# A change to a kernel

A Trainium2 kernel in raw Bass. Each change is traced through the code before it is run; then its result is given, and at the end why.

## The inputs

From the reference program:

~~~python
D_MODEL = 2048
BATCH = 1
SEQ = 512
DEPTH = 1
PLE_DIM = 256
D_CONV = D_MODEL // 2
CONV_K = 3
D_REC = D_MODEL // 2
HG_HEAD_DIM = 128
HG_HEADS = D_REC // HG_HEAD_DIM
HG_VDIM = D_REC // HG_HEADS
CHUNK = 64
EPS = 1e-6
LB_FLOOR = 1e-30
IN_SPLITS = [D_CONV, D_CONV, D_CONV, D_CONV,
             D_REC, D_REC, D_REC, D_REC,
             D_MODEL, D_MODEL]
IN_COLS = sum(IN_SPLITS)
ATTN_WIDTH = D_MODEL // 2
HEAD_DIM_ATTN = 128
N_HEADS_ATTN = ATTN_WIDTH // HEAD_DIM_ATTN
DILATION_PATTERNS = ((128, 1), (512, 4), (2048, 16))
RET_WIDTH = D_MODEL // 2
N_HEADS_RET = 4
RET_V_DIM = RET_WIDTH // N_HEADS_RET
RET_QK_DIM = RET_V_DIM // 2
RET_CHUNK = 128
MIX_WIDTH = ATTN_WIDTH + RET_WIDTH
IN_SPLIT_SIZES = (ATTN_WIDTH, ATTN_WIDTH, ATTN_WIDTH, ATTN_WIDTH,
                  N_HEADS_RET * RET_QK_DIM, N_HEADS_RET * RET_QK_DIM, RET_WIDTH, RET_WIDTH)
IN_PROJ_WIDTH = sum(IN_SPLIT_SIZES)
NORM_EPS = 1e-6
MASK_VALUE = -1e30
_drawn_inputs = setup_inputs
def setup_inputs(seed=0):
    out = dict(first_inputs(seed))
    for name, value in second_inputs(seed + 1).items():
        if name != "x":
            out[name + "_2"] = value
    return out
def setup_inputs(seed=0):
    import zlib
    import numpy as np
    out = dict(_drawn_inputs(seed))
    spreads = {}
    factors = {'norm_mix_g': 3.964,
     'hg_norm_g': 8.0,
     'ple_norm_g': 8.0,
     'final_norm_g': 2.703,
     'norm_gain_2': 8.0,
     'b_ada_2': 3.572,
     'final_gain_2': 2.844}
    for name, (base, spread) in spreads.items():
        noise = np.random.default_rng([zlib.crc32(name.encode()), seed]).standard_normal(out[name].shape)
        drawn = base * np.exp(spread * noise) if base else spread * noise
        out[name] = __import__('jax').numpy.asarray(drawn.astype(out[name].dtype))
    for name, factor in factors.items():
        out[name] = (out[name] * factor).astype(out[name].dtype)
    return out
~~~

## The kernel

This version passes the check below. Parts that the changes do not touch are left out, as marked.

~~~python
from collections import deque
import numpy as np
import concourse.bass as bass
from concourse import mybir
F32 = mybir.dt.float32
F32R = mybir.dt.float32r
F16 = mybir.dt.float16
U16 = mybir.dt.uint16
ALU = mybir.AluOpType
ACT = mybir.ActivationFunctionType
S = 512
D = 2048
EPS = 1e-6
# ... lines 14 to 24 left out
for _n, _w in [("mix_g", 16), ("conv", 24), ("lb", 8), ("hg_g", 8), ("ple_g", 16), ("fin_g", 16),
# ... lines 26 to 29 left out
class Signal:
    def __init__(self, nc, name, by=1):
        self.sem, self.by, self.n, self.at = nc.alloc_semaphore(name), by, 0, {}
    def step(self, *events):
        self.n += self.by
        for e in events:
            assert e not in self.at, e
            self.at[e] = self.n
        return self.by
# ... lines 39 to 41 left out
    def wait_ge(self, signal, value):
        if self.met.get(signal, 0) < value:
            self.e.wait_ge(signal.sem, value)
            self.met[signal] = value
# ... lines 46 to 150 left out
HALF = [slice(0, 256), slice(256, 512)]
# ... lines 152 to 162 left out
def build(nc, xT, pT, vec, logits, cst, masks, ident, w_in, w_a, w_b, w_o, w_gate, w_proj,
# ... lines 164 to 166 left out
    T, A, V, G, Y = (Engine(e) for e in (nc.tensor, nc.scalar, nc.vector, nc.gpsimd, nc.sync))
    base = 16512
    def sb(name, shape, dt, at):
        return nc.alloc_sbuf_tensor_at(name, [128] + shape, dt, offset=base + at)
    RAW = sb("RAW", [NRAW, 2, 512], F32, 0)
    WH = sb("WH", [NSPL, 2, 512], F32R, 16384)
    WL = sb("WL", [NSPL, 2, 512], F32R, 28672)
# ... lines 174 to 180 stand in the diff
    MOD = sb("MOD", [48], F32, C0 + 3072 + 4 * NVEC)
    SM = sb("SM", [96], F32, C0 + 3264 + 4 * NVEC)
    LOGI = sb("LOGI", [8], F32, C0 + 3648 + 4 * NVEC)
    W0 = C0 + 3680 + 4 * NVEC
    def vcol(name, j):
        a, w = VEC[name]
        assert j < w
        return VV[:, a + j:a + j + 1]
# ... lines 189 to 191 left out
    bank = [nc.alloc_psum_tensor(f"bank{i}", [128, 512], F32) for i in range(8)]
    dense = Signal(nc, "dense_matmuls")
    side = Signal(nc, "side_matmuls")
# ... lines 195 to 213 left out
    def take(n, low, high):
        got = [b for b in age if shared[0] or low <= b < high][:n]
# ... lines 216 to 219 left out
    def special_bank(key, by, event):
        b = take(1, NDENSE, 8)[0]
        banks[key] = b
        was, held[b] = held[b], (by, event)
        return bank[b], was
# ... lines 225 to 227 left out
    def pe_dense(name, xh, xl, ready, swap=False, kmap=None, fed=False, cols=slice(0, 512)):
# ... lines 229 to 234 left out
        for k in range(nk):
# ... lines 236 to 243 left out
            for q, i, parts in work:
# ... lines 245 to 253 left out
                for j in parts:
# ... lines 255 to 265 left out
                    ins = nc.tensor.matmul(bank[b][:, cols], l, r[:, cols], start=first, stop=final)
                    done = [(name, i)] * (j == 2 and q == nk - 1)
                    done += [("unit", n)] * (j == 2 and k % 2 == 1 and (q, i) == work[-1][:2])
                    if done:
                        ins.then_inc(dense.sem, dense.step(*done))
# ... lines 271 to 274 left out
    def act_dense(name, feed=None, ahead=2):
        for k in range(NK[name]):
            n = FIRST[name] + k // 2
            while made["hi"] < hi_upto(n, k):
                m = made["hi"]
                made["hi"] += 1
                if m == 0:
                    yield from feed.upto(1)
                    A.wait_ge(ld["w0"], (yield ld["w0"], 0))
                    nc.scalar.copy(WH[:, 0, 0], RAW[:, 0, 0]).then_inc(hi.sem, hi.step("first"))
                    A.wait_ge(raw[0], (yield raw[0], 0))
                    nc.scalar.copy(WH[:, 0, 1], RAW[:, 0, 1]).then_inc(hi.sem, hi.step(0))
# ... lines 287 to 290 left out
                nc.scalar.copy(WH[:, m % NSPL], RAW[:, m % NRAW]).then_inc(hi.sem, hi.step(m))
# ... lines 292 to 296 left out
    def dve_dense(name, feed=None, ahead=2):
        for k in range(NK[name]):
            n = FIRST[name] + k // 2
            while made["lo"] < lo_upto(n, k):
                m = made["lo"]
                made["lo"] += 1
                if m == 0:
                    yield from feed.upto(1)
                    for k2, event in ((0, "first"), (1, 0)):
                        V.wait_ge(hi, (yield hi, event))
                        nc.vector.tensor_tensor(WL[:, 0, k2], RAW[:, 0, k2], WH[:, 0, k2].bitcast(F32), ALU.subtract
                                                ).then_inc(lo.sem, lo.step(event))
# ... lines 309 to 312 left out
                nc.vector.tensor_tensor(WL[:, m % NSPL], RAW[:, m % NRAW], WH[:, m % NSPL].bitcast(F32),
                                        ALU.subtract).then_inc(lo.sem, lo.step(m))
# ... lines 315 to 328 left out
    def sp_dense(name):
        for k in range(NK[name]):
            n = FIRST[name] + k // 2
            while made["load"] < load_upto(n, k):
# ... lines 333 to 341 stand in the diff
        nc.scalar.activation(y, m, ACT.Ln).then_inc(act.sem, act.step((key, "ln")))
        A.wait_ge(act, (yield act, (key, "ln")))
        nc.scalar.activation(y, y, ACT.Exp, scale=-0.5).then_inc(act.sem, act.step((key, "y")))
    def rsqrt_dve(key, scale, m, y, t, eps=EPS):
        V.wait_ge(side, (yield side, (key, "sum")))
        nc.vector.tensor_scalar(m, bank[banks[key]][:, :], scale, eps, ALU.mult, ALU.add
# ... lines 348 to 360 left out
    SC = sb("SC", [5, 512], F32, 73728 + 11 * 2048)
# ... lines 362 to 370 left out
    VN = sb("VN", [4, 512], F32, W0 + 24576)
    O = sb("O", [8, 512], F32, W0 + 32768)
    YA = sb("YA", [8, 512], F32, W0 + 49152)
    CGB = sb("CGB", [4, 514], F32, W0 + 65536)
# ... lines 375 to 380 stand in the diff
    CH = [slice(128 * c, 128 * c + 128) for c in range(4)]
    def feed_raw_act():
        A.wait_ge(ld["vec"], (yield ld["vec"], 0))
        for k in range(16):
            A.wait_ge(xload[k], (yield xload[k], 0))
            nc.scalar.activation(XH1[:, k], X0[:, k], ACT.Copy, scale=vcol("mix_g", k)
                                 ).then_inc(xhi.sem, xhi.step(("raw", k)))
            for j in range(max(k - 2, 0) if k < 11 else k - 1, 16 if k == 15 else k if k > 9 else k - 1):
                if j > 4:
                    A.wait_ge(dve, (yield dve, ("acc0", j - 4)))
                nc.scalar.activation(SC[:, SQ_AT[j % 4] if j else 2], X0[:, j], ACT.Square
# ... lines 392 to 401 left out
    def feed_raw_dve():
        V.wait_ge(ld["vec"], (yield ld["vec"], 0))
        for k in range(16):
            V.wait_ge(xhi, (yield xhi, ("raw", k)))
            nc.vector.scalar_tensor_tensor(
                out=XL1[:, k], in0=X0[:, k], scalar=vcol("mix_g", k), in1=XH1[:, k].bitcast(F32),
                op0=ALU.mult, op1=ALU.subtract).then_inc(xlo.sem, xlo.step(("raw", k)))
            for j in range(k - 2, 16 if k == 15 else k - 1):
                if j > 0:
# ... lines 411 to 413 left out
                    nc.vector.tensor_tensor(SC[:, 2], SC[:, 2], SC[:, SQ_AT[j % 4]], ALU.add
                                            ).then_inc(dve.sem, dve.step(("acc0", j)))
            yield
    def feed_h_act():
        for k in range(16):
            A.wait_ge(dve, (yield dve, ("nrm", k)))
            nc.scalar.activation(XH[:, k], X0[:, k], ACT.Copy, scale=vcol("mix_g", k)
                                 ).then_inc(xhi.sem, xhi.step(("h", k)))
            yield
    def feed_h_dve():
        for k in range(17):
# ... lines 425 to 430 left out
            if k > 0:
                V.wait_ge(xhi, (yield xhi, ("h", k - 1)))
                nc.vector.scalar_tensor_tensor(
                    out=XL[:, k - 1], in0=X0[:, k - 1], scalar=vcol("mix_g", k - 1),
                    in1=XH[:, k - 1].bitcast(F32), op0=ALU.mult, op1=ALU.subtract
# ... lines 436 to 454 left out
    def norm0_pe():
# ... lines 456 to 459 left out
        T.wait_ge(dve, (yield dve, "ones"))
        ones_sum(b, SC[:, 2], ("r0", "sum"))
# ... lines 462 to 469 left out
    def bound_dve():
        V.wait_ge(ld["vec"], (yield ld["vec"], 0))
        nc.vector.tensor_tensor(T8, vall("lb"), vall("lb"), ALU.subtract).then_inc(dve.sem, dve.step("lb0"))
# ... lines 473 to 477 left out
        nc.vector.tensor_tensor(LBV, T8, T8, ALU.subtract).then_inc(dve.sem, dve.step("lb3"))
# ... lines 479 to 490 left out
    FU = [EE[:, 0], EE[:, 1], XX[:, 0], XX[:, 1]]
# ... lines 492 to 547 left out
    def forget_dve(half):
# ... lines 549 to 555 left out
        for i in range(4):
            V.wait_ge(dense, (yield dense, (("fl", half), i)))
            src = bank[banks["fl", half][i]][:, :]
            if half:
                nc.vector.tensor_copy(LF[:, i], src).then_inc(ev_d.sem, ev_d.step((("fl", half), i)))
            else:
                nc.vector.tensor_tensor(LF[:, i], src, R0[:, :], ALU.mult
# ... lines 563 to 572 left out
        for i in range(4):
            V.wait_ge(act, (yield act, ("f_ln", half, i)))
            nc.vector.scalar_tensor_tensor(out=FT[i], in0=LF[:, i], scalar=0.0, in1=FT[i], op0=ALU.min,
                                           op1=ALU.subtract).then_inc(dve.sem, dve.step(("f_ls", half, i)))
# ... lines 577 to 590 left out
    def hgrn_pe(i, hh):
# ... lines 592 to 599 left out
        def diagonal():
# ... lines 601 to 603 left out
            for n in range(8):
                y = 64 * (n % 2)
                t = slice(64 * n, 64 * n + 64)
                ins = nc.tensor.matmul(b[y:y + 64, t], kk[:, t], q[:, t], start=True, stop=True, tile_position=(0, y))
            ins.then_inc(side.sem, side.step(("prod", hh, 0)))
        def within_halves(lev):
# ... lines 610 to 612 left out
            for n in range(8):
                y = 64 * (n % 2)
                t = XX[:, lev % 3, 64 * n:64 * n + 64]
                ins = nc.tensor.matmul(b[y:y + 64, 32 * n:32 * n + 32].rearrange("p (n x) -> p n x", x=h), t,
                                       late(t, lev), start=True, stop=True, tile_position=(0, y))
            ins.then_inc(side.sem, side.step(("prod", hh, lev)))
        def across_halves():
            b = yield from product_bank(7)
            T.wait_ge(dve, (yield dve, ("xl", hh, 7)))
            for c in range(4):
                ins = nc.tensor.matmul(b[0:64, 64 * c:64 * c + 64], XX[:, 1, 128 * c:128 * c + 64],
                                       XX[:, 1, 128 * c + 64:128 * c + 128], start=True, stop=True,
                                       tile_position=(0, 0))
            ins.then_inc(side.sem, side.step(("prod", hh, 7)))
        def across_chunks():
# ... lines 628 to 631 left out
            nc.tensor.matmul(b[:, CH[1]], XX[:, 2, CH[2]], XX[:, 2, CH[3]], start=True, stop=True
                             ).then_inc(side.sem, side.step(("prod", hh, 8)))
# ... lines 634 to 636 left out
            nc.tensor.matmul(b[:, end], XX[:, 0, CH[1]], XX[:, 0, end], start=True, stop=True
                             ).then_inc(side.sem, side.step(("prod", hh, 9)))
# ... lines 639 to 657 left out
        b2, was = special_bank(("hn", hh), dve, (("hn", hh), "m"))
# ... lines 659 to 663 left out
        for c in range(4):
            ins = nc.tensor.matmul(b[:, 128 * c:512], VN[:, c, 128 * i:128 * i + 128], AT[:, 640 * c:512 * c + 512],
                                   start=c == 0, stop=c == 3)
# ... lines 667 to 674 stand in the diff
        half = hh // 4
        lf, r = LF[:, i], RR[:, :]
        def take(lev):
            A.wait_ge(side, (yield side, ("prod", hh, lev)))
            b = bank[banks["prod", hh, lev]]
            if hh:
                A.wait_ge(side, (yield side, ("av", hh - 1)))
            else:
                A.wait_ge(pool, (yield pool, "at0"))
            if lev == 8:
                nc.scalar.copy(AT[:, 128:256], b[:, 0:128]).then_inc(act.sem, act.step())
                nc.scalar.copy(AT[:, 1408:1536], b[:, 128:256]).then_inc(act.sem, act.step(("take", hh, 8)))
            else:
                av = AT[:, 0:1024].rearrange("p (c t) -> p c t", c=2)[:, :, 256:512]
                nc.scalar.copy(av, b[:, :].rearrange("p (c t) -> p c t", c=2)
                               ).then_inc(act.sem, act.step(("take", hh, 9)))
        for lev in range(1, 10):
            h = 1 << (lev - 1)
            E = EE[:, lev % 2]
# ... lines 694 to 704 left out
            elif lev == 1:
                A.wait_ge(dve, (yield dve, (("hn", hh - 1), "r")))
            else:
                A.wait_ge(side, (yield side, (("hn", hh - 1), "sum")))
# ... lines 709 to 714 left out
            nc.scalar.activation(vw(E)[:, :, :h], vw(r)[:, :, :h], ACT.Exp
                                 ).then_inc(act.sem, act.step(("low", hh, lev)))
# ... lines 717 to 719 left out
        yield from take(9)
        yield
# ... lines 722 to 727 stand in the diff
        yield
    def hgrn_dve(i, hh):
        half = hh // 4
        lf, kk, q, r = LF[:, i], KK[:, i], Q[:, i], RR[:, :]
        def take(lev):
            b = bank[banks["prod", hh, lev]]
            if lev == 0:
                at, src = ATD, b[:, :].rearrange("p (c t) -> p c t", c=4)
                msk = MASK[:, 0].unsqueeze(1).broadcast_to([128, 4, 128])
                V.wait_ge(ld["msk"], (yield ld["msk"], 0))
                if hh:
                    V.wait_ge(side, (yield side, ("av", hh - 1)))
                else:
                    V.wait_ge(pool, (yield pool, "at0"))
            else:
                h = 1 << (lev - 1)
                at = ATD.rearrange("p c (n x) -> p c n x", x=2 * h)[:, :, :, h:]
                src = b[:, 0:256].rearrange("p (c n x) -> p c n x", c=4, x=h)
                msk = late(MASK[:, lev], lev).unsqueeze(1).broadcast_to([128, 4, 64 // h, h])
                V.wait_ge(dve, (yield dve, ("take", hh, lev - 1)))
            V.wait_ge(side, (yield side, ("prod", hh, lev)))
            nc.vector.copy_predicated(at, msk, src).then_inc(dve.sem, dve.step(("take", hh, lev)))
        for lev in range(1, 10):
            h, u = 1 << (lev - 1), lev % 2
            E, X = EE[:, u], XX[:, lev % 3]
# ... lines 753 to 757 left out
            if lev > 3:
                V.wait_ge(side, (yield side, ("prod", hh, lev - 3)))
# ... lines 760 to 763 left out
            V.wait_ge(act, (yield act, ("low", hh, lev)))
# ... lines 765 to 778 left out
                yield from take(lev - 3)
                yield from take(lev - 2)
            yield
# ... lines 782 to 787 stand in the diff
        nc.vector.scalar_tensor_tensor(
            out=O[:, hh], in0=bank[banks["av", hh]][:, :], scalar=vcol("hg_g", hh), in1=XX[:, 1],
            op0=ALU.mult, op1=ALU.mult).then_inc(dve.sem, dve.step(("o", hh)))
# ... lines 791 to 798 left out
    SGT = sb("SGT", [512], F32, C0 + 1024)
    def conv_dve(half):
        for i in range(4):
            j = 4 * half + i
            V.wait_ge(ev_d, (yield ev_d, (("xa", half), i)))
            nc.vector.tensor_scalar(YA[:, j], CGB[:, i, 0:512], vcol("conv", j), None, ALU.mult
                                    ).then_inc(dve.sem, dve.step(("conv0", j)))
            V.wait_ge(dve, (yield dve, ("conv0", j)))
            nc.vector.scalar_tensor_tensor(out=YA[:, j], in0=CGB[:, i, 1:513], scalar=vcol("conv", 8 + j),
# ... lines 808 to 811 left out
            nc.vector.scalar_tensor_tensor(out=YA[:, j], in0=CGB[:, i, 2:514], scalar=vcol("conv", 16 + j),
# ... lines 813 to 816 left out
    def silu_act(name, tmp):
        for i in range(4):
# ... lines 819 to 824 left out
            nc.scalar.activation(TMP[:, i % 2], bank[banks[name][i]][:, :], ACT.Sigmoid
                                 ).then_inc(act.sem, act.step(("silu", name, i)))
    def silu_dve(name, dst, ready):
        for i in range(4):
            V.wait_ge(act, (yield act, ("silu", name, i)))
            nc.vector.tensor_tensor(TMP[:, i % 2], TMP[:, i % 2], bank[banks[name][i]][:, :], ALU.mult
# ... lines 831 to 836 left out
    def split_act(tag, dst, src, made_by, gone=None):
        for k in range(len(made_by)):
# ... lines 839 to 841 left out
            nc.scalar.copy(dst[:, k], src[:, k]).then_inc(xhi.sem, xhi.step((tag, k)))
            yield
    def split_dve(tag, dst, src, high, n):
        for k in range(n):
            V.wait_ge(xhi, (yield xhi, (tag, k)))
            nc.vector.tensor_tensor(dst[:, k], src[:, k], high[:, k].bitcast(F32), ALU.subtract
# ... lines 848 to 912 left out
    XT = sb("XT", [16, 512], F32, W0 + 49152)
    X1 = sb("X1", [16, 512], F32, W0)
    PH = sb("PH", [2, 512], F32R, W0 + 32768)
# ... lines 916 to 921 stand in the diff
    WG = sb("WG", [5, 128], F32, W0 + 49152)
    R1, R12 = NN[:, 1], NN[:, 3]
    GG = SM[:, 64:80]
# ... lines 925 to 930 left out
    def feed_g_act():
        for k in range(16):
            A.wait_ge(dve, (yield dve, ("gn", k)))
            A.wait_ge(dense, (yield dense, (("wo", 3), 3)))
            nc.scalar.activation(XH[:, k], GT[:, k % 4], ACT.Copy, scale=vcol("ple_g", k)
                                 ).then_inc(xhi.sem, xhi.step(("g", k)))
            yield
    def feed_g_dve():
        for k in range(17):
            if k < 16:
                V.wait_ge(dve, (yield dve, ("r_ple", "r")))
                if k < 4:
                    V.wait_ge(side, (yield side, ("r_ple", "sum")))
# ... lines 944 to 948 left out
            if k > 0:
                V.wait_ge(xhi, (yield xhi, ("g", k - 1)))
                nc.vector.scalar_tensor_tensor(
                    out=XL[:, k - 1], in0=GT[:, (k - 1) % 4], scalar=vcol("ple_g", k - 1),
                    in1=XH[:, k - 1].bitcast(F32), op0=ALU.mult, op1=ALU.subtract
# ... lines 954 to 963 left out
    def feed_h2_dve():
        for k in range(17):
# ... lines 966 to 977 left out
            if k > 0:
                V.wait_ge(xhi, (yield xhi, ("h2", k - 1)))
                nc.vector.scalar_tensor_tensor(
                    out=XL[:, k - 1], in0=GT[:, (k - 1) % 4], scalar=MOD[:, k - 1:k],
                    in1=XH[:, k - 1].bitcast(F32), op0=ALU.add, op1=ALU.subtract
# ... lines 983 to 990 left out
    def spill_dve():
        V.wait_ge(dve, (yield dve, ("r_1", "r")))
        V.wait_ge(pool, (yield pool, ("acc2", 11)))
        for k in range(16):
            V.wait_ge(dve, (yield dve, ("h2n", min(k + 1, 15))))
            nc.vector.scalar_tensor_tensor(out=X1[:, k], in0=X1[:, k], scalar=vcol("fin_g", k), in1=R1,
# ... lines 997 to 1011 left out
    PT = sb("PT", [4, 512], F32, W0 + 65536)
    PP = sb("PP", [2, 512], F32, W0 + 73728)
    TB = sb("TB", [TOEP], F32, W0 + 77824)
    TN = sb("TN", [4, 512], F32, W0 + 81408)
    CT = sb("CT", [2, TOEP], F16, W0 + 89600)
# ... lines 1017 to 1022 stand in the diff
        for c in range(4):
            if c == 0:
# ... lines 1025 to 1029 left out
            nc.tensor.matmul(b[:, :], YY[:, 9 + 2 * r, 128 * c:128 * c + 128], YY[:, 8 + 2 * r],
                             start=True, stop=True).then_inc(side.sem, side.step(("rs", r, c)))
            yield
        for u in range(2):
# ... lines 1034 to 1039 left out
            for c in range(4):
                ins = nc.tensor.matmul(b[:, :], V2[:, c, 256 * r + 128 * u:256 * r + 128 * u + 128], PT[:, c],
                                       start=c == 0, stop=c == 3)
                if c == 3:
                    ins.then_inc(side.sem, side.step(("rv", r, u)))
            yield
# ... lines 1046 to 1053 stand in the diff
    def retention_act(r, left):
        A.wait_ge(ld["cst"], (yield ld["cst"], 0))
        A.wait_ge(dve, (yield dve, "lg"))
# ... lines 1057 to 1066 left out
        for u in range(2):
            A.wait_ge(side, (yield side, ("rv", r, u)))
            nc.scalar.copy(YY[:, 8 + 2 * r + u], bank[banks["rv", r, u]][:, :]
                           ).then_inc(act.sem, act.step(("ry", r, u)))
            A.wait_ge(act, (yield act, ("ry", r, u)))
            A.wait_ge(dve, (yield dve, ("rtb", r)))
            nc.scalar.activation(TN[:, u], YY[:, 8 + 2 * r + u], ACT.Square
# ... lines 1074 to 1079 stand in the diff
        yield
    def retention_dve(r, left):
        V.wait_ge(act, (yield act, ("rex", r)))
# ... lines 1083 to 1088 left out
        for c in range(4):
            yield
            V.wait_ge(side, (yield side, ("rs", r, c)))
            V.wait_ge(dve, (yield dve, ("rtb", r)))
            if r:
                V.wait_ge(side, (yield side, ("rv", r - 1, 1)))
            nc.vector.tensor_tensor(PT[:, c], bank[banks["rs", r, c]][:, :],
                                    TB[:, 384 - 128 * c:896 - 128 * c], ALU.mult
                                    ).then_inc(dve.sem, dve.step(("rp", r, c)))
        yield
        yield
# ... lines 1100 to 1105 stand in the diff
        V.wait_ge(dve, (yield dve, (("rn", r), "r")))
        for u in range(2):
            nc.vector.tensor_tensor(YY[:, 8 + 2 * r + u], YY[:, 8 + 2 * r + u], TN[:, 3], ALU.mult
# ... lines 1109 to 1112 left out
    def attention_pe(h, K, Vt, left):
        half, j = h // 4, h % 4
        def scores(i):
# ... lines 1116 to 1119 left out
            nc.tensor.matmul(b[:, :], YY[:, h, 128 * i:128 * i + 128], K[:, j], start=True, stop=True
                             ).then_inc(side.sem, side.step(("as", h, i)))
# ... lines 1122 to 1124 left out
        for i in range(4):
# ... lines 1126 to 1132 left out
            for c in range(4):
                ins = nc.tensor.transpose(b[:, 128 * c:128 * c + 128], PP[:, i % 2, 128 * c:128 * c + 128],
                                          IDN[:, :])
                if c == 3:
                    ins.then_inc(side.sem, side.step(("at", h, i)))
# ... lines 1138 to 1143 left out
        for c in range(4):
            ins = nc.tensor.matmul(b[:, :], Vt[:, c, 128 * j:128 * j + 128], PT[:, c], start=c == 0, stop=c == 3)
            if c == 3:
                ins.then_inc(side.sem, side.step(("ao", h)))
# ... lines 1148 to 1150 left out
    def attention_act(h, left):
# ... lines 1152 to 1160 left out
        for i in range(4):
# ... lines 1162 to 1166 left out
            A.wait_ge(side, (yield side, ("at", h, i)))
            if h:
                A.wait_ge(side, (yield side, ("ao", h - 1)))
            else:
                A.wait_ge(side, (yield side, ("rv", 3, 1)))
            nc.scalar.copy(PT[:, :, 128 * i:128 * i + 128],
                           bank[banks["at", h, i]][:, :].rearrange("p (c t) -> p c t", c=4)
# ... lines 1174 to 1178 left out
        A.wait_ge(side, (yield side, ("ao", h)))
        nc.scalar.copy(YY[:, h], bank[banks["av", 8 + h]][:, :]).then_inc(act.sem, act.step(("ay", h)))
        left.discard(h)
        yield
    def attention_dve(h, left):
        sl = -float(2.0 ** -(h + 1))
        def soft(i):
            P, st = PP[:, i % 2], SS[:, 4 * (i % 2):4 * (i % 2) + 4]
            V.wait_ge(side, (yield side, ("as", h, i)))
            V.wait_ge(dve, (yield dve, ("atb", h)))
            if i > 1:
                V.wait_ge(side, (yield side, ("at", h, i - 2)))
            elif h:
                V.wait_ge(side, (yield side, ("at", h - 1, i + 2)))
            nc.vector.tensor_tensor_reduce(P, bank[banks["as", h, i]][:, :], TB[:, 384 - 128 * i:896 - 128 * i],
# ... lines 1194 to 1230 left out
    A2 = sb("A2", [512], F32, W0 + 73728)
    G2 = sb("G2", [4, 512], F32, W0 + 75776)
# ... lines 1233 to 1245 left out
    def feed_y_act():
        for k in KORDER:
            A.wait_ge(dve, (yield dve, ("gated", k)))
            A.wait_ge(dense, (yield dense, ("unit", FIRST["z", 4] + k // 2)))
            nc.scalar.copy(XH[:, k], YY[:, k]).then_inc(xhi.sem, xhi.step(("y", k)))
            yield
    def feed_y_dve():
        for k in KORDER:
            V.wait_ge(xhi, (yield xhi, ("y", k)))
            nc.vector.tensor_tensor(XL[:, k], YY[:, k], XH[:, k].bitcast(F32), ALU.subtract
# ... lines 1256 to 1258 left out
    def pe():
        shared[0] = True
# ... lines 1261 to 1267 stand in the diff
        for half in range(2):
            if half:
# ... lines 1270 to 1296 left out
            yield from pe_dense(("wo", g), XH, XL, "m", fed=g == 0)
        for g in range(4):
            yield from pe_dense(("proj", g), PH, PL, "p")
# ... lines 1300 to 1307 stand in the diff
        b1, was1 = special_bank("r_1", dve, ("r_1", "m"))
        b2, was2 = special_bank("r_12", dve, ("r_12", "m"))
        T.wait_ge(was2[0], (yield was2))
        T.wait_ge(pool, (yield pool, ("acc2", 11)))
        T.wait_ge(dve, (yield dve, "wg"))
        ones_sum(b2, AC[:, 1], None, stop=False)
        nc.tensor.matmul(b2[:, :], WG[:, 4], AC[:, 0], start=False, stop=False)
        for i in range(4):
            T.wait_ge(act, (yield act, ("sq2", 12 + i)))
            ins = nc.tensor.matmul(b2[:, :], WG[:, i], SQ2[:, 2 + i], start=False, stop=i == 3)
            if i == 3:
                ins.then_inc(side.sem, side.step(("r_12", "sum")))
        T.wait_ge(was1[0], (yield was1))
        ones_sum(b1, AC[:, 0], None, stop=False)
        for i in range(4):
            ones_sum(b1, SQ2[:, 2 + i], ("r_1", "sum") if i == 3 else None, start=False, stop=i == 3)
# ... lines 1324 to 1353 left out
        yield from pe_dense(("out", 3), XH, XL, "y", kmap=KORDER, fed=True, cols=HALF[0])
        turns.specials.append(idle(2))
        turns.specials.append(out_norm_pe(0))
        yield from pe_dense(("out", 4), XH, XL, "y", kmap=KORDER, fed=True, cols=HALF[1])
        yield from out_norm_pe(1)
    def out_norm_pe(h):
# ... lines 1360 to 1369 stand in the diff
        turns = act_turns
        A.use(LNEXP)
        nc.scalar.dma_start(VV[:, :], vec).then_inc(ld["vec"].sem, ld["vec"].step(0))
        turns.specials.append(start_part("act", bound_act(), rsqrt_act("r0", SC[:, 3], R0[:, :])))
        yield from act_dense(("fl", 0), raw_feed["act"], 1)
        yield from turns.finish(turns.specials)
        for half in range(2):
# ... lines 1377 to 1384 left out
            for i in range(4):
# ... lines 1386 to 1391 left out
                nc.scalar.activation(Q[:, i], bank[banks["q", half][i]][:, :], ACT.Sigmoid
                                     ).then_inc(act.sem, act.step(("qsig", half, i)))
            yield from act_dense(("iv", half))
            for i in range(4):
                A.wait_ge(dense, (yield dense, (("iv", half), i)))
                nc.scalar.copy(VN[:, i], bank[banks["iv", half][i]][:, :]
# ... lines 1398 to 1401 left out
            for i in range(4):
                A.wait_ge(dense, (yield dense, (("cg", half), i)))
                A.wait_ge(dve, (yield dve, ("lf", half, 3)))
                nc.scalar.copy(CGB[:, i, 2:], bank[banks["cg", half][i]][:, :]
# ... lines 1406 to 1416 left out
        for g in range(4):
# ... lines 1418 to 1421 left out
            for i in range(4):
# ... lines 1423 to 1425 left out
                nc.scalar.activation(M[:, 4 * g + i], bank[banks["ga", g][i]][:, :], ACT.Sigmoid
# ... lines 1427 to 1429 left out
        for g in range(4):
# ... lines 1431 to 1433 left out
            for i in range(4):
# ... lines 1435 to 1440 left out
                nc.scalar.activation(SG[:, i], bank[banks["gb", g][i]][:, :], ACT.Sigmoid
# ... lines 1442 to 1449 left out
        for g in range(4):
            yield from act_dense(("wo", g), None if g else m_feed)
            if g == 0:
# ... lines 1453 to 1455 left out
                for k in range(2):
                    nc.scalar.copy(PH[:, k], PR[:, k]).then_inc(xhi.sem, xhi.step(("p", k)))
            for i in range(4):
                j = 4 * g + i
                A.wait_ge(ev_d, (yield ev_d, (("wo", g), i)))
                if j == 0:
                    dst = AC[:, 0]
                    A.wait_ge(xlo, (yield xlo, ("o", 7)))
                else:
                    dst = GT[:, i]
                    if j > 4:
                        A.wait_ge(pool, (yield pool, ("acc1", j - 4)))
                    else:
                        A.wait_ge(dve, (yield dve, ("m", 15)))
# ... lines 1470 to 1475 stand in the diff
                A.wait_ge(ev_d, (yield ev_d, (("wo", 3), 3)))
                nc.scalar.copy(XT[:, j], bank[banks["proj", g][i]][:, :]
                               ).then_inc(ev_a.sem, ev_a.step((("proj", g), i)))
            if g == 0:
                yield from rsqrt_act("r_ple", NN[:, 0], NN[:, 1])
                turns.specials.append(rows_of(g_feed["act"], 16))
        for g in range(4):
            yield from act_dense(("gate", g), g_feed["act"])
            for i in range(4):
# ... lines 1485 to 1490 left out
                nc.scalar.activation(GT[:, i], bank[banks["gate", g][i]][:, :], ACT.Sigmoid
# ... lines 1492 to 1504 left out
        A.wait_ge(side, (yield side, ("r_1", "sum")))
        A.wait_ge(xlo, (yield xlo, ("h2", 15)))
        for i in range(4):
            A.wait_ge(dense, (yield dense, (("qr", 0), i)))
            nc.scalar.copy(YY[:, 8 + 2 * i], bank[banks["qr", 0][i]][:, :]
# ... lines 1510 to 1513 left out
        for i in range(4):
            A.wait_ge(dense, (yield dense, (("kr", 0), i)))
            nc.scalar.activation(YY[:, 9 + 2 * i], bank[banks["kr", 0][i]][:, :], ACT.Copy, scale=SCALE
# ... lines 1517 to 1524 left out
        for half in range(2):
            yield from act_dense(("vr", half))
            A.wait_ge(spilled, (yield spilled, 15))
            for i in range(4):
                A.wait_ge(dense, (yield dense, (("vr", half), i)))
                nc.scalar.copy(V2[:, i, 512 * half:512 * half + 512], bank[banks["vr", half][i]][:, :]
# ... lines 1531 to 1535 left out
        for half in range(2):
            K, Vt = (KB, VB) if half else (KA0, VA0)
            yield from act_dense(("qa", half))
            for i in range(4):
                A.wait_ge(dense, (yield dense, (("qa", half), i)))
                nc.scalar.activation(YY[:, 4 * half + i], bank[banks["qa", half][i]][:, :], ACT.Copy, scale=SCALE
# ... lines 1542 to 1544 left out
            for name, dst in (("ka", K), ("va", Vt)):
                yield from act_dense((name, half))
                if half:
                    A.wait_ge(side, (yield side, ("rv", 3, 1)))
                for i in range(4):
                    A.wait_ge(dense, (yield dense, ((name, half), i)))
                    nc.scalar.copy(dst[:, i], bank[banks[name, half][i]][:, :]
# ... lines 1552 to 1554 left out
        for zb in ZBASE:
# ... lines 1556 to 1565 left out
            for i in range(4):
# ... lines 1567 to 1570 left out
                nc.scalar.activation(TZ[:, i], bank[banks["z", zb][i]][:, :], ACT.Sigmoid
# ... lines 1572 to 1574 left out
        for g in range(3):
            yield from act_dense(("out", g), y_feed["act"])
            if g == 0:
                A.wait_ge(side, (yield side, ("ao", 7)))
                A.wait_ge(dve, (yield dve, ("gated", 7)))
            for i in range(4):
# ... lines 1581 to 1584 left out
                nc.scalar.activation(G2[:, i] if j else A2[:, :], X3[:, j], ACT.Square
                                     ).then_inc(act.sem, act.step(("sq3", j)))
                A.wait_ge(act, (yield act, ("sq3", j)))
                nc.scalar.activation(X3[:, j], X3[:, j], ACT.Copy, scale=vcol("fg2", j)
                                     ).then_inc(act.sem, act.step(("x4", j)))
        for h in range(2):
            yield from act_dense(("out", 3 + h), y_feed["act"])
            A.use(LNEXP)
            for i in range(4):
# ... lines 1594 to 1596 left out
                nc.scalar.activation(G2[:, i, HALF[h]], X3[:, 12 + i, HALF[h]], ACT.Square
# ... lines 1598 to 1602 left out
    def squares_act(g):
        for j in range(4 * g, 4 * g + 4):
            A.wait_ge(dve, (yield dve, ("x2", j)))
            for u in range(2):
                scale = vcol("fin_g", j) if u else 1.0
                if j == 0:
                    A.wait_ge(side, (yield side, ("r_ple", "sum")))
                    dst = AC[:, u]
# ... lines 1611 to 1619 left out
    def out_norm_act(h):
# ... lines 1621 to 1623 left out
        nc.scalar.activation(N2[:, 1, HALF[h]], N2[:, 0, HALF[h]], ACT.Ln
                             ).then_inc(act.sem, act.step(("r_out", h, "ln")))
        A.wait_ge(act, (yield act, ("r_out", h, "ln")))
        nc.scalar.activation(N2[:, 1, HALF[h]], N2[:, 1, HALF[h]], ACT.Exp, scale=-0.5
                             ).then_inc(act.sem, act.step(("r_out", h, "y")))
    def out_norm_dve(h):
        m, y, t = (N2[:, i, HALF[h]] for i in range(3))
        if h == 0:
            yield from idle(4)
        V.wait_ge(side, (yield side, ("r_out", h, "sum")))
        nc.vector.tensor_scalar(m, bank[banks["r_out", h]][:, HALF[h]], 1.0 / D, EPS, ALU.mult, ALU.add
# ... lines 1635 to 1646 left out
        for k in range(0, 12, 2):
            for i in range(2):
                V.wait_ge(act, (yield act, ("x4", k + i)))
            nc.vector.tensor_tensor(X3[:, k:k + 2, HALF[h]], X3[:, k:k + 2, HALF[h]],
# ... lines 1651 to 1653 left out
        for k in range(12, 16):
            V.wait_ge(act, (yield act, ("sq3", k, h)))
            nc.vector.scalar_tensor_tensor(
                out=X3[:, k, HALF[h]], in0=X3[:, k, HALF[h]], scalar=vcol("fg2", k), in1=y, op0=ALU.mult,
# ... lines 1658 to 1660 left out
    def out_sp(h):
        if h == 0:
            yield from idle(7)
        for k in range(0, 16, 2):
            last = k + (k >= 12)
            Y.wait_ge(dve, (yield dve, ("out", last, h)))
            nc.sync.dma_start(ov[:, k:k + 2, HALF[h]], X3[:, k:k + 2, HALF[h]]
# ... lines 1668 to 1672 left out
    def first_norm_dve():
        yield from idle(4)
        V.wait_ge(dve, (yield dve, ("r_12", "r")))
# ... lines 1676 to 1685 stand in the diff
                                    ).then_inc(dve.sem, dve.step(*(["wg"] if i == 3 else [])))
# ... lines 1687 to 1693 stand in the diff
        yield from turns.finish(turns.specials)
        for half in range(2):
# ... lines 1696 to 1703 left out
            for i in range(4):
                V.wait_ge(act, (yield act, ("qsig", half, i)))
                nc.vector.tensor_tensor(Q[:, i], bank[banks["q", half][i]][:, :], Q[:, i], ALU.mult
# ... lines 1707 to 1712 left out
            for i in range(4):
                V.wait_ge(dense, (yield dense, (("xa", half), i)))
                V.wait_ge(ev_a, (yield ev_a, (("cg", half), i)))
                nc.vector.tensor_tensor(CGB[:, i, 2:], CGB[:, i, 2:], bank[banks["xa", half][i]][:, :], ALU.mult
# ... lines 1717 to 1722 left out
            for i in range(4):
# ... lines 1724 to 1726 left out
                nc.vector.tensor_tensor(YA[:, j], YA[:, j], bank[banks["bg", half][i]][:, :], ALU.mult
# ... lines 1728 to 1737 left out
        for g in range(4):
# ... lines 1739 to 1743 left out
            for i in range(4):
                V.wait_ge(dense, (yield dense, (("wa", g), i)))
                V.wait_ge(ev_a, (yield ev_a, (("ga", g), i)))
                nc.vector.tensor_tensor(M[:, 4 * g + i], M[:, 4 * g + i], bank[banks["wa", g][i]][:, :], ALU.mult
                                        ).then_inc(ev_d.sem, ev_d.step((("wa", g), i)))
        o_feed = Feed(split_dve("o", YL, O, YH, 8))
        for g in range(4):
# ... lines 1751 to 1759 left out
            for i in range(4):
# ... lines 1761 to 1763 left out
                nc.vector.tensor_tensor(SG[:, i], SG[:, i], bank[banks["wb", g][i]][:, :], ALU.mult
# ... lines 1765 to 1769 left out
        for g in range(4):
            yield from dve_dense(("wo", g), None if g else m_feed)
            if g == 0:
                for k in range(2):
                    V.wait_ge(xhi, (yield xhi, ("p", k)))
                    nc.vector.tensor_tensor(PL[:, k], PR[:, k], PH[:, k].bitcast(F32), ALU.subtract
                                            ).then_inc(xlo.sem, xlo.step(("p", k)))
            for i in range(4):
# ... lines 1778 to 1780 left out
                nc.vector.tensor_tensor(X1[:, j], XT[:, j], bank[banks["wo", g][i]][:, :], ALU.add
                                        ).then_inc(ev_d.sem, ev_d.step((("wo", g), i)))
# ... lines 1783 to 1788 stand in the diff
        nc.vector.tensor_scalar(GG, MOD[:, 16:32], 1.0, None, ALU.add).then_inc(dve.sem, dve.step("gg0"))
        V.wait_ge(dve, (yield dve, "gg0"))
        nc.vector.tensor_tensor(GG, GG, vall("ng"), ALU.mult).then_inc(dve.sem, dve.step("gg"))
        V.wait_ge(dve, (yield dve, "gg"))
        nc.vector.tensor_tensor(GF, GG, vall("fin_g"), ALU.mult).then_inc(dve.sem, dve.step("gf"))
# ... lines 1794 to 1808 left out
        yield from rsqrt_dve("r_12", 1.0 / D, NN[:, 0], R12, NN[:, 2], eps=EPS * EPS)
# ... lines 1810 to 1815 left out
        nc.vector.scalar_tensor_tensor(out=LG, in0=LOGI[:, :], scalar=0.0, in1=L8, op0=ALU.min, op1=ALU.subtract
# ... lines 1817 to 1831 left out
        for zb in ZBASE:
# ... lines 1833 to 1841 left out
            for i in range(4):
# ... lines 1843 to 1845 left out
                nc.vector.tensor_tensor(YY[:, k], YY[:, k], bank[banks["z", zb][i]][:, :], ALU.mult
# ... lines 1847 to 1850 left out
        for g in range(5):
            yield from dve_dense(("out", g), y_feed["dve"])
            c = HALF[g - 3] if g > 2 else slice(0, 512)
            for i in range(4):
# ... lines 1855 to 1857 left out
                nc.vector.scalar_tensor_tensor(
                    out=X3[:, j, c], in0=bank[banks["out", g][i]][:, c], scalar=MOD[:, 32 + j:33 + j],
# ... lines 1860 to 1864 left out
    def pool_program():
# ... lines 1866 to 1868 left out
        for hh in range(8):
            if hh:
                G.wait_ge(act, (yield act, ("low", hh - 1, 9)))
            nc.gpsimd.memset(RR[:, :], 0.0).then_inc(pool.sem, pool.step(("r", hh)))
        for j in range(1, 16):
            G.wait_ge(act, (yield act, ("sq1", j)))
            if j > 1:
                G.wait_ge(pool, (yield pool, ("acc1", j - 1)))
            nc.gpsimd.tensor_tensor(AC[:, 0], AC[:, 0], GT[:, j % 4], ALU.add
                                    ).then_inc(pool.sem, pool.step(("acc1", j)))
        for j in range(1, 12):
            for u in range(2):
# ... lines 1881 to 1883 left out
                nc.gpsimd.tensor_tensor(AC[:, u], AC[:, u], SQ2[:, u], ALU.add
# ... lines 1885 to 1892 left out
        for j in range(1, 12):
# ... lines 1894 to 1896 left out
            nc.gpsimd.tensor_tensor(A2[:, :], A2[:, :], G2[:, j % 4], ALU.add
                                    ).then_inc(pool.sem, pool.step(("acc3", j)))
    def sp():
# ... lines 1900 to 1961 left out
        Y.wait_ge(side, (yield side, ("ao", 7)))
# ... lines 1963 to 2014 left out
~~~

## The check

Each version is built for the chip and then run in the instruction-level simulator with its race detector on. The run must end, and the outputs must be finite and agree with the reference within bounds. A version can fail by a data race, a semaphore race, a deadlock, NaN or inf, wrong values, a read of memory that it has not written, or a refusal by the build. The simulator fills memory that was never written with NaN and refuses most reads of bytes that still belong to an earlier tile.

## Change 1, to the kernel above

~~~diff
--- before.py
+++ after.py
@@ -174,7 +174,8 @@
     XH = sb("XH", [16, 512], F32R, 40960)
     XL = sb("XL", [16, 512], F32R, 73728)
     C0 = 106496
-    ONES = sb("ONES", [128], F32, C0)
+    ONES_R = sb("ONES_R", [128], F32R, C0)
+    ONES = ONES_R[:, :].bitcast(F32)
     IDN = sb("IDN", [128], F32, C0 + 512)
     MASK = sb("MASK", [8, 128], U16, C0 + 1024)
     VV = sb("V", [NVEC], F32, C0 + 3072)
@@ -333,9 +334,13 @@
                 yield from load_unit()
             yield from sp_turns.after_step()
     def ones_sum(out, src, event=None, start=True, stop=True):
-        ins = nc.tensor.matmul(out[:, :], ONES[:, :], src, start=start, stop=stop)
+        ins = nc.tensor.matmul(out[:, :], ONES, src, start=start, stop=stop)
         if event:
             ins.then_inc(side.sem, side.step(event))
+    def ones_sum2(out, high, low, event):
+        nc.tensor.matmul(out[:, :], ONES_R[:, :], high, start=True, stop=False)
+        nc.tensor.matmul(out[:, :], ONES_R[:, :], low, start=False, stop=True
+                         ).then_inc(side.sem, side.step(event))
     def rsqrt_act(key, m, y):
         A.use(LNEXP)
         A.wait_ge(dve, (yield dve, (key, "m")))
@@ -375,6 +380,8 @@
     RR = sb("RR", [512], F32, W0 + 73760)
     EE = sb("EE", [2, 512], F32, W0 + 75808)
     XX = sb("XX", [3, 512], F32, W0 + 79904)
+    EL = sb("EL", [512], F32R, W0 + 75808)
+    EH = sb("EH", [512], F32R, W0 + 79904 + 4096)
     AT = sb("AT", [2560], F32, W0 + 86048)
     TMP = sb("TMP", [2, 512], F32, W0 + 94240)
     ATD = AT[:, :].rearrange("p (c x) -> p c x", x=640)[:, :, 0:128]
@@ -667,8 +674,10 @@
             if c == 3:
                 ins.then_inc(side.sem, side.step(("av", hh)))
         yield
-        T.wait_ge(act, (yield act, ("osq", hh)))
-        ones_sum(b2, EE[:, 0], (("hn", hh), "sum"))
+        yield
+        T.wait_ge(act, (yield act, ("osh", hh)))
+        T.wait_ge(dve, (yield dve, ("osl", hh)))
+        ones_sum2(b2, EH[:, :], EL[:, :], (("hn", hh), "sum"))
         yield
         yield
     def hgrn_act(i, hh):
@@ -722,6 +731,9 @@
         A.wait_ge(side, (yield side, ("av", hh)))
         nc.scalar.activation(EE[:, 0], bank[banks["av", hh]][:, :], ACT.Square
                              ).then_inc(act.sem, act.step(("osq", hh)))
+        A.wait_ge(act, (yield act, ("osq", hh)))
+        nc.scalar.copy(EH[:, :], EE[:, 0]).then_inc(act.sem, act.step(("osh", hh)))
+        yield
         yield
         yield
         yield from rsqrt_act(("hn", hh), XX[:, 0], XX[:, 1])
@@ -782,6 +794,10 @@
         yield
         yield
         yield
+        V.wait_ge(act, (yield act, ("osh", hh)))
+        nc.vector.tensor_tensor(EL[:, :], EE[:, 0], EH[:, :].bitcast(F32), ALU.subtract
+                                ).then_inc(dve.sem, dve.step(("osl", hh)))
+        yield
         yield
         yield from rsqrt_dve(("hn", hh), 1.0 / 128, XX[:, 0], XX[:, 1], EE[:, 1])
         V.wait_ge(dve, (yield dve, (("hn", hh), "r")))
@@ -916,6 +932,7 @@
     PL = sb("PL", [2, 512], F32R, W0 + 36864)
     PR = sb("PR", [2, 512], F32, W0 + 40960)
     AC = sb("AC", [2, 512], F32, W0 + 45056)
+    AQ = sb("AQ", [2, 512], F32R, W0 + 45056)
     GT = sb("GT", [4, 512], F32, W0 + 81920)
     NN = sb("NN", [4, 512], F32, W0 + 90112)
     SQ2 = sb("SQ2", [6, 512], F32, W0 + 32768)
@@ -1017,6 +1034,7 @@
     CM = sb("CM", [3, TOEP], F16, W0 + 93184)
     LG = SM[:, 80:88]
     L8 = SM[:, 88:96]
+    TQ = sb("TQ", [2, 512], F32R, W0 + 81408)
     SS = sb("SS", [8], F32, W0 + 98560)
     TP = TN[:, 0:2].rearrange("p a b -> p (a b)")[:, 0:TOEP]
     def retention_pe(r, left):
@@ -1046,8 +1064,9 @@
         yield
         b, was = special_bank(("rn", r), dve, (("rn", r), "m"))
         T.wait_ge(was[0], (yield was))
-        T.wait_ge(dve, (yield dve, ("rsqs", r)))
-        ones_sum(b, TN[:, 0], (("rn", r), "sum"))
+        T.wait_ge(act, (yield act, ("rsqh", r)))
+        T.wait_ge(dve, (yield dve, ("rsql", r)))
+        ones_sum2(b, TQ[:, 1], TQ[:, 0], (("rn", r), "sum"))
         yield
         left.discard(r)
         yield
@@ -1074,6 +1093,8 @@
                                  ).then_inc(act.sem, act.step(("rsq", r, u)))
             yield
         yield
+        A.wait_ge(dve, (yield dve, ("rsqs", r)))
+        nc.scalar.copy(TQ[:, 1], TN[:, 0]).then_inc(act.sem, act.step(("rsqh", r)))
         yield
         yield from rsqrt_act(("rn", r), TN[:, 2], TN[:, 3])
         left.discard(r)
@@ -1100,6 +1121,9 @@
         for u in range(2):
             V.wait_ge(act, (yield act, ("rsq", r, u)))
         nc.vector.tensor_tensor(TN[:, 0], TN[:, 0], TN[:, 1], ALU.add).then_inc(dve.sem, dve.step(("rsqs", r)))
+        V.wait_ge(act, (yield act, ("rsqh", r)))
+        nc.vector.tensor_tensor(TQ[:, 0], TN[:, 0], TQ[:, 1].bitcast(F32), ALU.subtract
+                                ).then_inc(dve.sem, dve.step(("rsql", r)))
         yield
         yield
         yield from rsqrt_dve(("rn", r), 1.0 / 256, TN[:, 2], TN[:, 3], TN[:, 0])
@@ -1261,7 +1285,7 @@
         turns = pe_turns
         T.wait_ge(dve, (yield dve, "ones"))
         for n in range(11):
-            nc.tensor.matmul(bank[7][:, 0:128], ONES[:, :], ONES[:, :], start=True, stop=True)
+            nc.tensor.matmul(bank[7][:, 0:128], ONES, ONES, start=True, stop=True)
         turns.specials.append(start_part("pe", None, norm0_pe()))
         yield from pe_dense(("fl", 0), XH1, XL1, "raw", fed=True)
         yield from turns.finish(turns.specials)
@@ -1300,8 +1324,9 @@
             if g == 0:
                 b, was = special_bank("r_ple", dve, ("r_ple", "m"))
                 T.wait_ge(was[0], (yield was))
-                T.wait_ge(pool, (yield pool, ("acc1", 15)))
-                ones_sum(b, AC[:, 0], ("r_ple", "sum"))
+                T.wait_ge(act, (yield act, "plh"))
+                T.wait_ge(dve, (yield dve, "pll"))
+                ones_sum2(b, AQ[:, 1], AQ[:, 0], ("r_ple", "sum"))
                 turns.specials.append(idle(16))
         for g in range(4):
             yield from pe_dense(("gate", g), XH, XL, "g", fed=True)
@@ -1360,10 +1385,10 @@
         b, was = special_bank(("r_out", h), dve, ("r_out", h, "m"))
         T.wait_ge(was[0], (yield was))
         T.wait_ge(pool, (yield pool, ("acc3", 11)))
-        nc.tensor.matmul(b[:, HALF[h]], ONES[:, :], A2[:, HALF[h]], start=True, stop=False)
+        nc.tensor.matmul(b[:, HALF[h]], ONES, A2[:, HALF[h]], start=True, stop=False)
         for i in range(4):
             T.wait_ge(act, (yield act, ("sq3", 12 + i, h)))
-            ins = nc.tensor.matmul(b[:, HALF[h]], ONES[:, :], G2[:, i, HALF[h]], start=False, stop=i == 3)
+            ins = nc.tensor.matmul(b[:, HALF[h]], ONES, G2[:, i, HALF[h]], start=False, stop=i == 3)
             if i == 3:
                 ins.then_inc(side.sem, side.step(("r_out", h, "sum")))
     def act_program():
@@ -1470,6 +1495,9 @@
                 nc.scalar.activation(dst, X1[:, j], ACT.Square).then_inc(act.sem, act.step(("sq1", j)))
         for g in range(4):
             yield from act_dense(("proj", g))
+            if g == 0:
+                A.wait_ge(pool, (yield pool, ("acc1", 15)))
+                nc.scalar.copy(AQ[:, 1], AC[:, 0]).then_inc(act.sem, act.step("plh"))
             for i in range(4):
                 j = 4 * g + i
                 A.wait_ge(dense, (yield dense, (("proj", g), i)))
@@ -1676,10 +1704,10 @@
         yield from rsqrt_dve("r_1", 1.0 / D, NN[:, 0], R1, NN[:, 2])
     def last_weights_dve():
         yield from idle(4)
-        nc.vector.tensor_scalar(WG[:, 4], ONES[:, :], EPS, None, ALU.mult
+        nc.vector.tensor_scalar(WG[:, 4], ONES, EPS, None, ALU.mult
                                 ).then_inc(dve.sem, dve.step())
         for i in range(4):
-            nc.vector.tensor_scalar(WG[:, i], ONES[:, :], vcol("fin_g", 12 + i), vcol("fin_g", 12 + i),
+            nc.vector.tensor_scalar(WG[:, i], ONES, vcol("fin_g", 12 + i), vcol("fin_g", 12 + i),
                                     ALU.mult, ALU.mult).then_inc(dve.sem, dve.step(("wg", i)))
             V.wait_ge(dve, (yield dve, ("wg", i)))
             nc.vector.tensor_scalar(WG[:, i], WG[:, i], EPS, None, ALU.add
@@ -1687,7 +1715,9 @@
             yield
     def dve_program():
         turns = dve_turns
-        nc.vector.memset(ONES[:, :], 1.0).then_inc(dve.sem, dve.step("ones"))
+        nc.vector.memset(SC[:, 4, 0:128], 1.0).then_inc(dve.sem, dve.step("ones0"))
+        V.wait_ge(dve, (yield dve, "ones0"))
+        nc.vector.tensor_copy(ONES_R[:, :], SC[:, 4, 0:128]).then_inc(dve.sem, dve.step("ones"))
         turns.specials.append(start_part("dve", bound_dve(),
                                          rsqrt_dve("r0", 1.0 / D, SC[:, 3], R0[:, :], SC[:, 4])))
         yield from dve_dense(("fl", 0), raw_feed["dve"], 1)
@@ -1783,6 +1813,9 @@
         for g in range(4):
             yield from dve_dense(("proj", g))
             if g == 0:
+                V.wait_ge(act, (yield act, "plh"))
+                nc.vector.tensor_tensor(AQ[:, 0], AC[:, 0], AQ[:, 1].bitcast(F32), ALU.subtract
+                                        ).then_inc(dve.sem, dve.step("pll"))
                 yield from rsqrt_dve("r_ple", 1.0 / D, NN[:, 0], NN[:, 1], NN[:, 2])
                 turns.specials.append(rows_of(g_feed["dve"], 16))
         V.wait_ge(dve, (yield dve, "mod"))
~~~

### Trace

1. The hunks in order.
 - `ONES_R` takes the F32R bytes of the old `ONES`, and `ONES` becomes an F32 bitcast view.
 - `ones_sum2` does two F32R matmuls into one bank, with one `side` step.
 - `EL` (W0+75808) and `EH` (W0+84000) are new F32R names.
 - Head norm: PE, ACT and DVE gain `osh` and `osl`, plus one yield each.
 - `AQ` lies on `AC`, with events `plh` and `pll`. `TQ` lies on `TN[:, 0:2]`, with events `rsqh` and `rsql`.
 - `ONES[:, :]` becomes `ONES` in the warm-up, out-norm and `WG` lines.
 - The ones are now made by a memset of `SC[:, 4, 0:128]` and a copy to `ONES_R`, with events `ones0` and `ones`.

2. Operand legality. The F32R operands of `ones_sum2` are written under F32R names: `ONES_R` by `tensor_copy`, `EH`, `AQ[:, 1]` and `TQ[:, 1]` by `nc.scalar.copy`, and `EL`, `AQ[:, 0]` and `TQ[:, 0]` by `tensor_tensor`. `WH` and `WL` already get their F32R data the same way. The bitcast view reads 1.0 unchanged. The plain F32 matmuls have F32 on both sides. The output is 512 fp32, one PSUM bank. No operand here is out of place.

3. Accumulation. The first matmul has `start=True, stop=False`, the second `start=False, stop=True`. They are adjacent on PE and write the same bank. The Trainium skill says the first matmul clears the bank's bits and the later one adds, and that matmuls complete in program order, so the increment on the second covers both. The operands are high = round(x) and low = x − high, so the sum is as near as the split dense products. Values hold.

4. Head addresses. `EE` covers 75808..79904, so `EL` is exactly `EE[:, 0]`. `XX` covers 79904..86048, and 79904+4096 is `XX[:, 2]`, so `EH` ends at 86048, where `AT` starts. Is `XX[:, 2]` still read when ACT writes `EH`? Its last user is level 8 (8 % 3 = 2), the matmul ending `("prod", hh, 8)`. ACT waits on that in `take(8)`, and on `av` before `osq`. Level 9 uses `XX[:, 0]`. That closes the old readers.

5. Head chain. `osq` writes `EE[:, 0]`; `A.wait_ge(act, ... ("osq", hh))` precedes the copy; DVE waits `osh` and subtracts in place with the same start and shape; PE waits `osh` and `osl`. DVE then waits `("hn", hh), "sum"` in `rsqrt_dve` and uses `XX[:, 0]`, `XX[:, 1]`, `EE[:, 1]`, none of them `EL` or `EH`.

6. Next head. Level 1 writes `EE[:, 1]` after `r`. Level 2 on ACT writes `EE[:, 0]` after `A.wait_ge(side, (("hn", hh - 1), "sum"))`, which now follows the reads of both `EL` and `EH`. DVE writes `XX[:, 2]` at level 2, after its own earlier wait on that sum. Heads 1 and 7 repeat this. `FU` names `EE[:, 0]`, `EE[:, 1]`, `XX[:, 0]` and `XX[:, 1]` but not `XX[:, 2]`; the guards at the head of `forget_dve` are left out.

7. Can the three streams block? ACT issues `osq` and `osh` in one turn, waiting only on `av`. DVE needs `osh`, PE needs `osl`, then `m`, then `rsqrt_act`: no cycle in the chain itself. Dense steps lie between, and the weight ring has NSPL = 12288/4096 = 3 slots. All three parts were lengthened by one yield, so their relative offsets at the norm are kept. The exact start turns are left out; no printed line closes a loop.

8. `AQ`. `AC[:, 0]` and `AC[:, 1]` are the bytes of `O[:, 6]` and `O[:, 7]` (32768 + 6·2048 = 45056). ACT waits `xlo ("o", 7)` before the first `AC` write, so `O[:, 7]` has been consumed before `plh` writes `AQ[:, 1]`. `plh` waits pool `("acc1", 15)`, DVE waits `plh` before the in-place subtract, PE waits both. The removed pool wait on PE is carried through `plh`. `squares_act` at j = 0 waits `("r_ple", "sum")` before writing `AC[:, u]`. Pool's `acc1` needs only earlier ACT squares, so nothing circles.

9. `TQ`. `rsqs` reads `TN[:, 0]` and `TN[:, 1]`; ACT waits `rsqs` and writes `TQ[:, 1]`; DVE waits `rsqh` and writes `TQ[:, 0]`; PE waits both. `rsqh` does not wait `rsql`. `t = TN[:, 0]` is written after the sum. For r+1, `TP` covers both slots; DVE has waited `sum` and ACT has waited `m`, which follows it. DVE also observes `rsqs` before `rsql` through `rsqh`. That holds for r = 0 through 3.

10. The ones. `SC[:, 4]` is written by DVE at the start. `ones0` guards the copy, and `rsqrt_dve("r0", ...)` uses the slot as `t` later on the same engine. Does ACT also write it? `feed_raw_act` squares into `SC[:, SQ_AT[j % 4] if j else 2]`. Slot 2 is the accumulator and reuse is at distance 4, so four distinct slots out of five suggest `SQ_AT` is some order of 0, 1, 3, 4, which includes 4.

11. The first ACT write to that slot then has j between 1 and 4, and `if j > 4:` gives it no `dve` wait. Row k squares j = k−2: k = 2 gives j = 0, k = 3 gives j = 1, k = 5 gives j = 3. Ordering with the DVE copy must come from earlier waits on ACT. Candidates: `bound_act()`, put in the ACT specials before `act_dense(("fl", 0)`, works with `bound_dve`, whose `lb0` steps come after `ones` on the same counter; and hi copy m = 3 must reuse slot 0, freed by PE unit 0, and PE starts with `T.wait_ge(dve, "ones")`. Either one orders the write. `SQ_AT`, `bound_act`'s body and `hi_upto` are left out, so this stays a residual doubt.

12. Space: no new bytes are allocated; every new name lies on existing storage. Out-norm and `WG` only change how the ones are spelled.

13. The printed lines show no certain fault. The riskiest new access is the use of `SC[:, 4]` against ACT's early squares; a data race follows if no earlier ACT wait covers `ones`. The bound part and PE's opening `ones` wait are the likely cover. Next in risk is `EH` over `XX[:, 2]`, closed by ACT's wait on `("prod", hh, 8)` and by the sum. The expectation is a pass, with a data race as the alternative.

Verdict before the run: it passes the check (chance of passing: 69 in 100).

### Result

The version failed with a data race.

~~~text
RaceCondition: Single-core race (core 0)
WRITE(SC_65) without proper synchronization with prior op READ(SC_65) which is DVE instruction #2, but this WRITE is only synchronized with DVE instructions through #0.
Prior Instruction I-123 : DVE TensorCopy wait:S[dve_work]>=1 out=[dt.float32r@ONES_R_54_set:[[128, 128], [1, 128]]] in=[dt.float32@SC_65_set+2048:[[2560, 128], [1, 128]]]  update:S[dve_work]++1
Current Instruction I-169 : ACT Activation out=[dt.float32@SC_65_set+2048:[[2560, 128], [1, 512]]] in=[dt.float32@X0_61_set+1536:[[8192, 128], [1, 512]], 0, 1, 0] func=ActivationFunctionType.Square  update:S[act_work]++1
~~~

## Trying a fix

Step 11 found it: offset 2048 is `SC[:, 4]`, and ACT's input offset 1536 is `X0[:, 3]`, so the square has j = 3 and no `dve` wait. DVE #2 is the new copy to `ONES_R`; ACT has observed only #0. ACT must wait for `ones` before its squares.

~~~diff
--- before.py
+++ after.py
@@ -388,4 +388,5 @@
     CH = [slice(128 * c, 128 * c + 128) for c in range(4)]
     def feed_raw_act():
+        A.wait_ge(dve, (yield dve, "ones"))
         A.wait_ge(ld["vec"], (yield ld["vec"], 0))
         for k in range(16):
~~~

The wait counts both the memset and the copy, so every ACT square follows the last early read of `SC[:, 4]`. DVE issues those two instructions first and needs nothing from ACT, so no cycle arises. No bytes move. The remaining risk is a fault that this early race hid: the reused `EH`, `AQ` or `TQ` bytes, or the turn order after the added yields in the head norm. Chance of passing: 77 in 100.

The patched version passed the check.

The run confirms that a wait of ACT on `ones` closes the race; the patched version was not run on a chip. The patch cures the fault and keeps the whole change. It orders slightly more than needed: the first scaled copies into `XH1` and the squares for j = 0 to 2 now wait for `ones` too, although only the square that writes `SC[:, 4]` needs it.

## Why change 1 failed

The deciding rule, from the Trainium skill's overview, is that engines run in parallel and are ordered only by semaphores. The old kernel was safe because its memset wrote `ONES` directly, and no DVE instruction that early touched slot 4.

On a chip the hazard is real: a square landing after the memset and before the copy would put squares into `ONES_R`. The head start of DVE makes that unlikely (not run).

The trace in hindsight. Step 10 reached the exact pair and step 11 computed that j = 3 comes at k = 5 with no `dve` wait, then, while noting a residual doubt, answered it with "Either one orders the write." Neither candidate was shown to come first.

`bound_act()` is only appended to `turns.specials`; `turns.finish(turns.specials)` stands after `act_dense(("fl", 0), ...)`, so nothing printed forces it ahead of the square.

The hi copy m = 3 is the fourth two-k weight unit. Three units fit the three slots that step 7 counted, so m = 3 is the first copy to reuse slot 0. The body of `hi_upto` is left out, so the printed lines alone do not settle how far the copies run ahead. The message does: at the square, ACT was synchronized with DVE only through #0, so neither candidate had covered the copy.

The guard `if j > 4:` against four rotating slots would have shown that the first round of squares was written for slots that no one else used. Step 13 then called a cover "likely" that no printed line supplied.

To carry over. When a change borrows a slot of a rotating scratch buffer on another engine, check the rotation's first-round writes, whose guard starts only at reuse. A wait that merely might run earlier does not close the race.
